# A change to a kernel

A Trainium2 kernel in raw Bass. Each change is traced through the code before it is run; then its result is given, and at the end why.

## The inputs

From the reference program:

~~~python
D_MODEL = 1024
BATCH = 1
SEQ = 256
DEPTH = 1
HEAD_DIM = 64
A_HEADS = 4
B_HEADS = 4
C_HEADS = 8
C_KV_HEADS = 2
A_W = A_HEADS * HEAD_DIM
B_W = B_HEADS * HEAD_DIM
C_QW = C_HEADS * HEAD_DIM
C_KVW = C_KV_HEADS * HEAD_DIM
N_BRANCH = 3
IN_SIZES = (A_W, A_W, A_W, B_W, B_W, B_W, B_HEADS, C_QW, C_KVW, C_KVW, D_MODEL, D_MODEL, D_MODEL)
IN_COLS = sum(IN_SIZES)
MOBA_BLOCK = 256
MOBA_TOPK = 3
Q_BLOCK = 128
WINDOW = 128
NUM_BUCKETS = 32
MAX_DISTANCE = 4096
D_FF = 2816
CONV_WIDTH = 3
EPS = 1e-6
NEG = -1e30
SCALE = HEAD_DIM ** -0.5
MEM_LEN = 256
D_MIX = D_MODEL
D_RWKV = D_MIX // 2
D_CONV = D_MIX - D_RWKV
RWKV_HEAD = 64
RWKV_HEADS = D_RWKV // RWKV_HEAD
CONV_WIDTH_2 = 31
DECAY_LORA = 64
AAA_LORA = 64
MV_LORA = 32
GATE_LORA = 128
XA_HEADS = 4
XA_HEAD_DIM = D_MODEL // XA_HEADS
D_FF_2 = -(-8 * D_MODEL // (3 * 256)) * 256
RMS_EPS = 1e-6
LN_EPS = 1e-5
GN_EPS = 64e-5
DECAY_SCALE = math.exp(-0.5)
N_RWKV_COLS = 3 * D_RWKV + DECAY_LORA + AAA_LORA + GATE_LORA
def setup_inputs(seed=0):
    out = dict(first_inputs(seed))
    for name, value in second_inputs(seed + 1).items():
        if name != "x":
            out[name + "_2"] = value
    return out
def setup_inputs(seed=0):
    import zlib
    import numpy as np
    out = dict(_drawn_inputs(seed))
    spreads = {}
    factors = {'sinks': 3.041, 'conv_b': 2.691, 'conv_ln_b_2': 4.463, 'k_k_2': 7.708, 'lnx_b_2': 5.841}
    for name, (base, spread) in spreads.items():
        noise = np.random.default_rng([zlib.crc32(name.encode()), seed]).standard_normal(out[name].shape)
        drawn = base * np.exp(spread * noise) if base else spread * noise
        out[name] = __import__('jax').numpy.asarray(drawn.astype(out[name].dtype))
    for name, factor in factors.items():
        out[name] = (out[name] * factor).astype(out[name].dtype)
    return out
~~~

## The kernel

This version passes the check below. Parts that the changes do not touch are left out, as marked.

~~~python
import itertools
import math
from contextlib import ExitStack
import numpy as np
import concourse.bass as bass
from concourse import mybir
F32 = mybir.dt.float32
F32R = mybir.dt.float32r
ALU = mybir.AluOpType
ACT = mybir.ActivationFunctionType
AX = mybir.AxisListType
P = 128
T = 256
TT = T // P
D = 1024
KD = D // P
HD = 64
D_FF = 2816
FT = D_FF // P
PAIRS = FT // 2
# ... lines 21 to 30 left out
RAW = 4
# ... lines 32 to 47 left out
FIRST_UNIT, _n = {}, 0
for _name, _count in STAGE_UNITS:
    FIRST_UNIT[_name] = _n
    _n += _count
UNIT_SIGNAL, _others = {}, 0
for _name, _count in STAGE_UNITS:
    for _i in range(_count):
# ... lines 55 to 60 left out
        if _slab is None:
            _others += 1
            UNIT_SIGNAL[FIRST_UNIT[_name] + _i] = ("out_ready", _others)
        else:
            UNIT_SIGNAL[FIRST_UNIT[_name] + _i] = ("slab_used", FIRST_SLAB[_name] + _slab + 1)
# ... lines 66 to 73 left out
FILL = {"ln1": 0, "merged": 1, "ln2": 2, "mem": 3, "g0": 4, "mixed": 5, "g2": 6, "xa": 7, "g4": 8}
# ... lines 75 to 81 left out
ACCS = {"w_o": 0, "down": 1, "out2": 2, "wo2": 3, "down2": 4}
X_READY = {"w_o": 0, "down": 2, "ln_f": 4, "y1": 6, "y3": 8, "y5": 10}
X_AT = {"w_o": (1, 2), "down": (3, 5), "ln_f": (4, 6), "y1": (7, 8), "y3": (9, 10)}
# ... lines 85 to 104 left out
IN2 = {"lora": 2, "gate": (5, 0), "value": (6, 1), "k": (3, 4), "r": (7, 8), "v": (9, 10)}
# ... lines 106 to 116 left out
def gate_place(i):
    stage = "gates_" + "abc"[i // 4]
    return FIRST_SLAB[stage] + i % 4, FIRST_UNIT[stage] + i % 4
def mem_place(i):
    stage, j = ("mem_a", i) if i < MEM_A else ("mem_b", i - MEM_A) if i < MEM_A + MEM_B else ("mem_c", i - MEM_A - MEM_B)
    return FIRST_SLAB[stage] + j, FIRST_UNIT[stage] + j + (stage == "mem_b" and j >= 2)
# ... lines 123 to 125 left out
SEMAPHORES = (
    "consts_in", "masks_ready", "x_in_0", "x_in_1", "small_in", "bias_rows_out", "bias_in", "row_gain_in", "norm_gain_in", "more_masks", "stat_set", "first_gain", "gain_spread", "first_hi", "first_lo", "mem_in", "y_out",
    "hi_ready", "lo_ready", "slab_used",
    "first_turned", "first_taps", "glu_out",
    "out_ready", "out_freed_0", "out_freed_1", "acc_ready", "acc_half", "half_sum", "half_bias",
    "sumsq_ready", "rms_ready", "xn_ready", "xt_ready", "hT_hi_ready", "hT_lo_ready", "x_ready",
    "dve_step",
    "fb_split", "bias_ps_ready", "bias_row_ready", "fb_ready", "z_ready", "e_ready",
# ... lines 134 to 140 stand in the diff
    "kksq_ready", "kksum_ready", "kkmax_ready", "kkrs_ready", "kkinv_ready", "kkb_ready", "rk_ready", "bonus_ready",
    "feat_ready", "r_scaled", "k_weighted", "tok_ready", "tok_evac", "prod1_ready", "prod1_evac", "pvec_in", "fb_hi", "bonus_evac", "vb_ready",
    "turned_ready", "z_mm", "l_mm", "z_st_ready", "tz_mm", "t_mm", "t_ready", "tt_ready",
    "mv_ready", "mv_evac", "r_mm", "r_evac", "u_mm", "u_evac", "s_mm", "s_ready", "y_mm", "y2_mm", "y2_evac", "ysum_ready",
    "gc_ready", "gsq_ready", "gvar_ready", "grs_ready", "ginv_ready", "gb_ready", "gain_ready", "y_final",
    "xs_ready", "xnegmax", "xprobs", "xnorm", "xpT_ready",
# ... lines 147 to 152 left out
        self.engine, self.semaphore, self.count, self.turn, self.per_turn = engine, semaphore, 0, None, 0
# ... lines 154 to 161 left out
def build(nc, x_in, mem_in, weights, fb_w, pairs_vec, vec_in, rows_in, masks_in, late_in, onehot_in, table_in,
          row_small, lora_in, bias_scratch, out):
    with ExitStack() as ctx:
        def sb(name, shape, dt=F32, where=ctx):
            return where.enter_context(nc.sbuf_tensor(name, shape, dt))
        sems = {name: ctx.enter_context(nc.semaphore(name)) for name in SEMAPHORES}
        raw_in = [ctx.enter_context(nc.semaphore(f"raw_in_{s}")) for s in range(RAW)]
        out_freed = [sems["out_freed_0"], sems["out_freed_1"]]
        ps = ctx.enter_context(nc.psum_tensor("ps", [P, 8, 512], F32))
        whole = ExitStack()
        raw = sb("raw", [P, RAW, SLAB], F32, whole)
        whole.close()
        w_lo = sb("w_lo", [P, RAW, SLAB], F32R)
        w_hi = sb("w_hi", [P, RAW, SLAB], F32R)
# ... lines 176 to 183 stand in the diff
        spare = sb("spare", [P, 512])
        row_gain = sb("row_gain", [P, D])
        pvec = sb("pvec", [P, PAIRS, 16])
        masks = sb("masks", [P, MASK_WIDTH])
        vec = sb("vec", [P, VECS])
        omu = sb("omu", [P, 14])
# ... lines 190 to 220 left out
        ub = sb("ub", [P, 2, 2, 2, T], F32, feed)
# ... lines 222 to 271 left out
        def bank(b):
            return ps[:, b, :]
# ... lines 274 to 278 left out
        def _(sp):
# ... lines 280 to 284 left out
            with sp.Fori(0, turns) as turn:
                for s in range(RAW):
                    sp.wait_ge(sems["slab_used"], turn * RAW + (s + 1))
                    src = weights[bass.ds(turn * RAW + (RAW + s), 1)].rearrange("a p n -> (a p) n")
                    sp.dma_start(raw[:, s, :], src).then_inc(raw_in[s], 16)
            for n in range((turns + 1) * RAW, SLABS):
                sp.wait_ge(sems["slab_used"], n - RAW + 1)
# ... lines 292 to 299 left out
        def _(pool):
# ... lines 301 to 329 left out
            pool.wait_ge(sems["slab_used"], FIRST_SLAB["w_o"])
# ... lines 331 to 337 left out
            pool.wait_ge(sems["g_lo_ready"], PAIRS)
# ... lines 339 to 347 left out
            pool.wait_ge(sems["hT_lo_ready"], KD * FILL["mixed"] + 4)
# ... lines 349 to 354 left out
        def _(act):
# ... lines 356 to 367 left out
            def sumsq(name, src, waits=None, between=None, tiles=range(TT)):
# ... lines 369 to 399 left out
            def unit(u, turn=0):
                signal, count = UNIT_SIGNAL[u]
                act.wait_ge(sems[signal], count + 4 * turn)
                return bank(u % 2)
            def evacuated(u, instruction):
                instruction.then_inc(out_freed[u % 2], 1)
            def wait_unit(u):
                act.wait_ge(out_freed[u % 2], u // 2 + 1)
# ... lines 408 to 492 left out
            for k in range(KD):
                act.wait_ge(sems["merged_ready"], k // 2 + 1)
                A(hT_hi[:, k, :], mg[:, k, :], ACT.Copy).then_inc(sems["hT_hi_ready"], 1)
# ... lines 496 to 503 left out
            def g_high(f, p, turn=0):
                act.wait_ge(sems["prod_ready"], PAIRS * f + p + 1 + 2 * turn)
                A(gT_hi[:, bass.ds(2 * p + 4 * turn, 2), :], ub[:, p % 2, 1, :, :],
                  ACT.Copy).then_inc(sems["g_hi_ready"], 1)
            def up_pair(p, turn=0):
                n, u = FIRST_SLAB["up"] + 2 * p, FIRST_UNIT["up"] + 2 * p
                for s in range(2):
# ... lines 511 to 515 left out
                    if s == 0 and p >= 2:
                        act.wait_ge(sems["g_lo_ready"], p - 1 + 2 * turn)
                    for c in range(2):
                        col = 4 * (2 * s + c)
                        A(ub[:, p % 2, s, c, :], src[:, c * T:(c + 1) * T], ACT.Identity,
                          bias=pvec[:, bass.ds(p + 2 * turn, 1), col + 3], scale=pvec[:, bass.ds(p + 2 * turn, 1), col + 2])\
                            .then_inc(sems["base_ready"], 1)
# ... lines 523 to 527 left out
                else:
                    act.wait_ge(out_freed[u % 2], u // 2 + 1 + 2 * turn)
                A(ub[:, p % 2, 0, :, :], ub[:, p % 2, 0, :, :], ACT.Silu).then_inc(sems["silu_ready"], 1)
# ... lines 531 to 575 left out
            def conv_out():
                act.wait_ge(sems["conv_mm"], 1)
                for i in range(4):
                    A(partial[:, i, :], bank(4 + i), ACT.Copy).then_inc(sems["conv_evac"], 1)
# ... lines 580 to 625 left out
                    A(rwide("P"), rwide("P"), ACT.Exp, scale=-DECAY_SCALE).then_inc(sems["decay_ready"], 1)
# ... lines 627 to 682 left out
            for t in range(4):
                A(hT_hi[:, t, :], cacc[:, t, :], ACT.Copy).then_inc(sems["hT_hi_ready"], 1)
            act.wait_ge(sems["gc_ready"], 1)
            for half in range(2):
                A(rwide("tmp")[:, half * 512:half * 512 + 512], bank(2 + half), ACT.Square).then_inc(sems["gsq_ready"], 1)
            act.wait_ge(sems["gvar_ready"], 1)
            A(rs[:, :], bank(FIRST_UNIT["mem_c"] % 2)[:, 0:T], ACT.Sqrt, scale=1.0 / HD, bias=m("gn_eps"))\
                .then_inc(sems["grs_ready"], 1)
            def acc_tile(name):
                return lambda t: (act.wait_ge(sems["acc_ready"], ACCS[name] + 1) if t == 0 else
                                  act.wait_ge(sems["slab_used"], ACC_END[name]))
            memory_until("gc")
            for t in range(4):
                act.wait_ge(sems["y_final"], t // 2 + 1)
                A(hT_hi[:, 4 + t, :], rt("kk", t), ACT.Copy).then_inc(sems["hT_hi_ready"], 1)
            splits(FIRST_SLAB["out2"] + 3)
            splits(FIRST_SLAB["mem_c"])
            root_table(1)
            sumsq("y1", lambda t: banks(4 + 2 * t, 2), acc_tile("out2"))
# ... lines 702 to 705 left out
            n0, u0, n_w = FIRST_SLAB["wq"], FIRST_UNIT["wq"], FIRST_SLAB["wo2"]
            def sumsq_acc(name, stage, t):
                sumsq(name, lambda t: banks(4 + 2 * t, 2), acc_tile(stage), tiles=(t,))
            def queries(h):
                evacuated(u0 + h, A(q2T[:, 2 * h:2 * h + 2, :].rearrange("p a n -> p (a n)"), unit(u0 + h), ACT.Copy,
# ... lines 711 to 717 left out
            def cross_transposed(h):
# ... lines 719 to 721 left out
                A(xpT[:, h % 2, :, :].rearrange("p a n -> p (a n)"), bank(CROSS_TURNED[h]), ACT.Copy)\
                    .then_inc(sems["xpT_evac"], 1)
            def cross_high(h):
                act.wait_ge(sems["xpv_ready"], h + 1)
                for j in range(2):
                    A(hT_hi[:, 2 * h + j, :], ps[:, CROSS_OUT[h], j * T:(j + 1) * T], ACT.Copy)\
# ... lines 728 to 733 left out
            for h in range(2):
# ... lines 735 to 738 left out
                if h == 0:
                    act.wait_ge(sems["slab_used"], n0 + 4)
# ... lines 741 to 748 left out
            splits(FIRST_SLAB["gu2"] - 1)
            root_table(0)
            sumsq_acc("y3", "wo2", 0)
            splits(FIRST_SLAB["gu2"])
            sumsq_tile("g4", "y3", 0)
            sumsq_acc("y3", "wo2", 1)
            fill_tile("g4", 0)
            sumsq_tile("g4", "y3", 1)
            fill_tile("g4", 1)
# ... lines 758 to 768 stand in the diff
                if p == 0:
# ... lines 770 to 777 stand in the diff
                gu_pair(p)
            with act.Fori(0, (PAIRS - 3) // 2) as turn:
                gu_pair(3, turn)
                gu_pair(4, turn)
            next_slab[0] = FIRST_SLAB["down2"] + 1 + AHEAD
            gu_high(PAIRS - 1)
# ... lines 784 to 787 left out
            A(tok[:, 1, 0, :], bank(6), ACT.Square, accum_out=stat[:, 40:41]).then_inc(sems["half_sum"], 1)
            act.wait_ge(sems["slab_used"], ACC_END["down2"])
            col = 4 * STATS["y5"] + 1
            A(tok[:, 1, 1, :], bank(7), ACT.Square, accum_out=stat[:, col:col + 1]).then_inc(sems["sumsq_ready"], 1)
# ... lines 792 to 796 left out
        def _(dve):
# ... lines 798 to 812 left out
            def unit(u, turn=0):
                signal, count = UNIT_SIGNAL[u]
                dve.wait_ge(sems[signal], count + 4 * turn)
                return bank(u % 2)
            def evacuated(u, instruction):
                instruction.then_inc(out_freed[u % 2], 1)
            def wait_unit(u, turn=0):
                dve.wait_ge(out_freed[u % 2], u // 2 + 1 + 2 * turn)
# ... lines 821 to 840 left out
            def fill_part(name, t, half, place):
                dve.wait_ge(sems["hT_hi_ready"], KD * FILL[name] + 2 * place + 2)
                ks, cols = slice(4 * half, 4 * half + 4), slice(t * P, (t + 1) * P)
                V.tensor_tensor(hT_lo[:, ks, cols], bank(transposed_half(t, half)).rearrange("p (k n) -> p k n", k=4),
                                hT_hi[:, ks, cols].bitcast(F32), ALU.subtract).then_inc(sems["hT_lo_ready"], 2)
# ... lines 846 to 902 left out
            def maxima(g):
                kind, _ = HEAD_GROUPS[g]
                dve.wait_ge(sems["scores_freed"], 2 * g + 2)
                both = ast[:, 56:88].rearrange("p (q h) -> p q h", q=TT)[:, :, 4 * g:4 * g + 4]
# ... lines 907 to 918 left out
                V.tensor_scalar(neg, both, -1.0, None, ALU.mult).then_inc(sems["negmax_ready"], 1)
# ... lines 920 to 945 left out
            V.tensor_tensor_scan(out=forget[:, 3, :], data0=m("ones_all")[0:4, 0:1].broadcast_to([4, T]), data1=forget[:, 2, :],
                                 initial=0.0, op0=ALU.mult, op1=ALU.add).then_inc(sems["cum_row_ready"], 1)
# ... lines 948 to 972 left out
            def gated(branch, q):
                u = FIRST_UNIT["proj_" + "abc"[branch]] + q
                gate = sig[:, 8 * branch + 2 * q:8 * branch + 2 * q + 2, :].rearrange("p a n -> p (a n)")
# ... lines 976 to 979 left out
            def merged(branch, q):
                part = mg[:, 2 * q:2 * q + 2, :].rearrange("p a n -> p (a n)")
                wait_unit(FIRST_UNIT["proj_" + "abc"[branch]] + q)
# ... lines 983 to 1019 left out
            def add_acc(name, tiles=range(TT)):
                for t in tiles:
                    if t == 0:
                        dve.wait_ge(sems["acc_ready"], ACCS[name] + 1)
                    else:
                        dve.wait_ge(sems["slab_used"], ACC_END[name])
                    V.tensor_tensor(x[:, t, :], x[:, t, :], banks(4 + 2 * t, 2), ALU.add).then_inc(sems["x_ready"], 1)
# ... lines 1027 to 1036 left out
            def g_low(f, p, turn=0):
                dve.wait_ge(sems["g_hi_ready"], PAIRS * f + p + 1 + 2 * turn)
                src = bank(6).rearrange("p (a n) -> p a n", a=2) if f and p == 0 else ub[:, p % 2, 1, :, :]
                V.tensor_tensor(gT_lo[:, bass.ds(2 * p + 4 * turn, 2), :], src,
                                gT_hi[:, bass.ds(2 * p + 4 * turn, 2), :].bitcast(F32), ALU.subtract)\
                    .then_inc(sems["g_lo_ready"], 1)
            def up_pair(p, turn=0):
                n, u = FIRST_SLAB["up"] + 2 * p, FIRST_UNIT["up"] + 2 * p
                for s in range(2):
# ... lines 1046 to 1050 left out
                    dve.wait_ge(sems["base_ready"], 4 * p + 2 * s + 2 + 8 * turn)
# ... lines 1052 to 1074 left out
                dve.wait_ge(sems["silu_ready"], p + 1 + 2 * turn)
                V.tensor_tensor(ub[:, p % 2, 1, :, :], ub[:, p % 2, 0, :, :], ub[:, p % 2, 1, :, :], ALU.mult)\
                    .then_inc(sems["prod_ready"], 1)
# ... lines 1078 to 1142 left out
            for i in range(11):
# ... lines 1144 to 1149 left out
                if i in IN2["value"]:
# ... lines 1151 to 1153 left out
                    gate = rwide("tmp")[:, half * 512:half * 512 + 512]
                    dst = gate if i == 1 else glu[:, 2 * half:2 * half + 2, TAPS - 1:]
                    if i != 1:
                        gate, src = (a.rearrange("p (a n) -> p a n", a=2) for a in (gate, src))
# ... lines 1158 to 1169 left out
                        do(V.tensor_tensor_scan(out=rt("P", t), data0=m("scan"), data1=rt("w", t), initial=0.0,
                                                op0=ALU.mult, op1=ALU.add))
# ... lines 1172 to 1189 left out
                    do(V.tensor_copy(pc[:, :, :], r4("P")[:, :, CHUNK - 1:T:CHUNK]))
# ... lines 1191 to 1267 left out
            for c in range(CHUNKS):
# ... lines 1269 to 1272 left out
                for e in range(2):
                    turned = turned_rows(c, e)
# ... lines 1275 to 1317 left out
            V.tensor_tensor(rwide("w"), rwide("w"), banks(6, 2), ALU.add).then_inc(sems["ysum_ready"], 1)
# ... lines 1319 to 1330 left out
            for half in range(2):
# ... lines 1332 to 1334 left out
                do(V.tensor_tensor(rwide("kk")[:, span], rwide("kk")[:, span], bank(2 + half), ALU.mult))
                settle()
                dve.wait_ge(sems["vb_ready"], 1)
                V.tensor_tensor(rwide("kk")[:, span], rwide("kk")[:, span], rwide("v")[:, span], ALU.add)\
                    .then_inc(sems["y_final"], 1)
            for t in range(4):
                dve.wait_ge(sems["y_final"], t // 2 + 1)
                fill_low(FILL["mixed"], 4 + t, rt("kk", t))
            splits(n_o + 2)
            def add_normed(name, gain, between=None, parts=1, tiles=range(TT)):
                dve.wait_ge(sems["row_gain_in"], 16 * (gain + 1))
                for t in tiles:
                    dve.wait_ge(sems["sumsq_ready"], STAT_AT[name, t])
                    do(V.tensor_tensor(xn[:, t, :], banks(4 + 2 * t, 2), row_gain[:, :], ALU.mult))
                    if t and between:
                        between()
                    inverse = inverse_rms(name, t)
                    for part in range(parts):
                        cols = slice(part * D // parts, (part + 1) * D // parts)
                        V.scalar_tensor_tensor(out=x[:, t, cols], in0=xn[:, t, cols], scalar=inverse, in1=x[:, t, cols],
                                               op0=ALU.mult, op1=ALU.add).then_inc(sems["x_ready"], 1)
# ... lines 1356 to 1360 left out
            n0, n_w = FIRST_SLAB["wq"], FIRST_SLAB["wo2"]
            splits(n0 + 2)
            def cross_max(h):
                dve.wait_ge(sems["xs_ready"], h + 1)
                do(V.tensor_reduce(cst[:, 2 * h:2 * h + 2], bank(2 + h % 2).rearrange("p (q n) -> p q n", q=TT), AX.X,
# ... lines 1366 to 1369 left out
            def cross_low(h):
                dve.wait_ge(sems["hT_hi_ready"], KD * FILL["xa"] + 2 * h + 2)
                for j in range(2):
                    fill_low(FILL["xa"], 2 * h + j, ps[:, CROSS_OUT[h], j * T:(j + 1) * T])
# ... lines 1374 to 1395 left out
            splits(n_w + 3)
            cross_low(3)
            splits(FIRST_SLAB["gu2"] - 1)
            add_normed("y3", 2, tiles=(0,))
            splits(FIRST_SLAB["gu2"])
            normed("g4", (0,), 2)
# ... lines 1402 to 1417 stand in the diff
                gu_pair(3, turn)
                gu_pair(4, turn)
            next_slab[0] = FIRST_SLAB["down2"] + 1 + AHEAD
            g_low(1, PAIRS - 1)
            splits(SLABS - 1)
            add_normed("y5", 3, parts=2, tiles=(0,))
            dve.wait_ge(sems["half_sum"], 1)
            V.tensor_scalar(stat[:, 41:42], stat[:, 40:41], 1.0 / D, EPS, ALU.mult, ALU.add).then_inc(sems["half_bias"], 1)
            for half in range(2):
# ... lines 1427 to 1429 left out
                do(V.tensor_tensor(xn[:, 1, cols], bank(6 + half), row_gain[:, cols], ALU.mult))
            inverse = inverse_rms("y5", 1)
            for half in range(2):
                cols = slice(half * 512, half * 512 + 512)
                V.scalar_tensor_tensor(out=x[:, 1, cols], in0=xn[:, 1, cols], scalar=inverse, in1=x[:, 1, cols],
                                       op0=ALU.mult, op1=ALU.add).then_inc(sems["x_ready"], 1)
        @block.tensor
        def _(pe):
            mm = nc.tensor.matmul
            def slab(n, turn=0):
                pe.wait_ge(sems["lo_ready"], n + 1 + SLABS_PER_TURN * turn)
                return w_hi[:, n % RAW, :], w_lo[:, n % RAW, :]
            def used(instruction):
                instruction.then_inc(sems["slab_used"], 1)
            def bank_free(u, turn=0):
                if u >= 2:
                    pe.wait_ge(out_freed[u % 2], u // 2 + 2 * turn)
            def operand(fill, k):
                pe.wait_ge(sems["hT_lo_ready"], KD * fill + k + 1)
            def three(dst, left, right, first, last):
                mm(dst, left[0], right[0], start=first, stop=False)
                mm(dst, left[0], right[1], start=False, stop=False)
                return mm(dst, left[1], right[0], start=False, stop=last)
            def features(n, u, fill, turn=0, tiles=2, between=None):
                bank_free(u, turn)
                hi, lo = slab(n, turn)
                for c in range(tiles):
                    if c and between:
                        between()
                    for k in range(KD):
                        if fill is not None and c == 0:
                            operand(fill, k)
# ... lines 1462 to 1467 stand in the diff
                hi, lo = slab(n)
                for c in range(2):
                    for k in range(KD):
                        w = slice(k * T + c * P, k * T + (c + 1) * P)
                        last = three(ps[:, u % 2, c * T:(c + 1) * T], (hi[:, w], lo[:, w]),
                                     (hT_hi[:, k, :], hT_lo[:, k, :]), k == 0, k == KD - 1)
                        if c == 1 and k == KD - 1:
                            used(last)
                        yield
            def unit_done(instruction):
                instruction.then_inc(sems["out_ready"], 1)
# ... lines 1479 to 1494 left out
            def first_features(n, u, waits):
                bank_free(u)
                hi, lo = w_hi[:, n % RAW, :], w_lo[:, n % RAW, :]
                for c in range(2):
                    for half in range(2):
                        for left, right in ((hi, hT_hi), (hi, hT_lo), (lo, hT_hi)):
                            if c == 0:
                                waits(half, left is lo, right is hT_lo)
                            for k in range(4 * half, 4 * half + 4):
                                w = slice(k * T + c * P, k * T + (c + 1) * P)
                                last = mm(ps[:, u % 2, c * T:(c + 1) * T], left[:, w], right[:, k, :],
                                          start=(k == 0 and left is hi and right is hT_hi), stop=(k == KD - 1 and left is lo))
                used(last)
            def first_slab(stage, name):
# ... lines 1509 to 1511 left out
                def ready(half, low_weights, low_rows):
                    if not low_weights:
                        pe.wait_ge(sems["hT_lo_ready" if low_rows else "hT_hi_ready"], KD * FILL[name] + 6 + 2 * half)
                first_features(FIRST_SLAB[stage], FIRST_UNIT[stage], ready)
            def token_products(name, left, ready, then=None, together=1, halves=False):
                n0, count = FIRST_SLAB[name], dict(STAGE_SLABS)[name]
                def product(i, t):
                    hi, lo = slab(n0 + i)
                    by_half = halves and t == 1 and i == count - 1
                    for one, other in itertools.product(range(2), range(2)):
                        half, kk = (one, other) if by_half else (other, one)
                        k = 2 * i + kk
                        a = [part[:, k, t * P:(t + 1) * P] for part in left]
                        w = slice(kk * D + half * 512, kk * D + half * 512 + 512)
                        last = three(bank(4 + 2 * t + half), a, (hi[:, w], lo[:, w]), k == 0, k == 2 * count - 1)
                        if by_half and (half, kk) == (0, 1):
                            last.then_inc(sems["acc_half"], 1)
                    if t == 1:
                        used(last)
                    elif i == count - 1:
                        last.then_inc(sems["acc_ready"], 1)
                for i in range(count - together):
                    ready(i)
                    for t in range(TT):
                        product(i, t)
                    if then:
                        then(i)
                for t in range(TT):
                    for i in range(count - together, count):
                        if t == 0:
                            ready(i)
                        product(i, t)
            def token_half(stage, name, s, t, between=None):
                n, u, place = FIRST_SLAB[stage] + s, FIRST_UNIT[stage] + s, KD * FILL[name] + 4 * t
                hi, lo = slab(n)
                dst, cols = ps[:, u % 2, t * T:(t + 1) * T], slice(t * P, (t + 1) * P)
                for part, rights in ((hT_hi, (hi, lo)), (hT_lo, (hi,))):
                    for k in range(KD):
                        if s == 0 and k % 4 == 0:
                            pe.wait_ge(sems["hT_hi_ready" if part is hT_hi else "hT_lo_ready"], place + 2 * (k // 4) + 2)
# ... lines 1552 to 1570 left out
            def turn_up(s):
                u = FIRST_UNIT["up"] + s
                pe.wait_ge(out_freed[u % 2], u // 2 + 1)
                turn_first(ub[:, 1, s, :, :].rearrange("p a n -> p (a n)"), bank(6 + s))
            def turn_in2():
                u = FIRST_UNIT["in2"] + 1
                pe.wait_ge(out_freed[u % 2], u // 2 + 1)
                turn_first(rwide("tmp")[:, 512:1024], bank(7))
            def turn_gu2():
                u = FIRST_UNIT["gu2"] + 1
                pe.wait_ge(out_freed[u % 2], u // 2 + 1)
                turn_first(ub[:, 0, 1, :, :].rearrange("p a n -> p (a n)"), bank(6))
            def token_narrow(n, u, first, width, between=None):
                hi, lo = slab(n)
# ... lines 1585 to 1602 left out
            def first_ready(half, low_weights, low_rows):
# ... lines 1604 to 1607 left out
                else:
                    pe.wait_ge(sems["hT_hi_ready"], KD * FILL["ln1"] + 4 * half + 4)
# ... lines 1610 to 1641 left out
            def scores(g, after):
                kind, _ = HEAD_GROUPS[g]
                pe.wait_ge(out_freed[after % 2], after // 2 + 1)
                pe.wait_ge(sems["scores_freed"], 2 * g)
                for pair in range(2):
                    qtile, ktile = {"A": (pair, 2 + pair), "B": (4 + pair, 6 + pair), "C": (8 + 2 * (g - 2) + pair, 12)}[kind]
# ... lines 1648 to 1661 left out
            def weighted_values(o):
# ... lines 1663 to 1666 left out
                for t, cols in enumerate((slice(0, T), slice(T, 384))):
                    for i in range(2):
                        col = {"A": 128 * pair + 64 * i, "B": 256 + 128 * pair + 64 * i, "C": 512 + 64 * i}[HEAD_GROUPS[g][0]]
                        last = mm(ps[64 * i:64 * i + 64, 6 + o % 2, t * P:T], v_tok[:, t, col:col + 64],
# ... lines 1671 to 1697 left out
            def gate_slab(i, between=None):
                n, u = gate_place(i)
                used(features(n, u, None, between=between))
            def project(branch):
                stage, depth = "proj_" + "abc"[branch], (2, 2, 4)[branch]
                n, u, width = FIRST_SLAB[stage], FIRST_UNIT[stage], (D, D, 512)[branch]
                for q in range(4):
                    if q == 0 or branch == 2 and q == 2:
                        hi, lo = slab(n + q // 2)
                    bank_free(u + q)
                    at = q % 2 if branch == 2 else q
                    for c in range(2):
                        for k in range(depth):
                            w = slice(k * width + (2 * at + c) * P, k * width + (2 * at + c + 1) * P)
                            last = three(ps[:, (u + q) % 2, c * T:(c + 1) * T], (hi[:, w], lo[:, w]),
                                         (oT_hi[:, 2 * branch + k, :], oT_lo[:, 2 * branch + k, :]), k == 0, k == depth - 1)
                    used(last) if UNIT_SIGNAL[u + q][0] == "slab_used" else unit_done(last)
# ... lines 1715 to 1722 left out
                gate_slab(i)
            gate_slab(7, transposed(3))
            values(3)
            pe.wait_ge(sems["oT_lo_ready"], 4)
            project(1)
            for i in range(8, 12):
# ... lines 1729 to 1746 stand in the diff
                if i == 5:
                    for u in (FIRST_UNIT["mem_a"] - 2, FIRST_UNIT["mem_a"] - 1):
                        pe.wait_ge(out_freed[u % 2], u // 2 + 1)
                    transpose_memory()
                pe.wait_ge(sems["g_lo_ready"], i + 1)
            def memory_slab(i):
                n, u = mem_place(i)
                bank_free(u)
                hi, lo = slab(n)
                for c in range(2):
                    for k in range(KD):
                        part = slice(c * P, (c + 1) * P)
                        if i < 4:
                            w = slice(k * T + c * P, k * T + (c + 1) * P)
                            left, right = (hi[:, w], lo[:, w]), (hTm_hi[:, k, :], hTm_lo[:, k, :])
                        else:
                            w = slice(k * T, (k + 1) * T)
                            left, right = (hTm_hi[:, k, part], hTm_lo[:, k, part]), (hi[:, w], lo[:, w])
                        last = three(ps[:, u % 2, c * T:(c + 1) * T], left, right, k == 0, k == KD - 1)
                        if c == 1 and k == KD - 1:
                            used(last)
                        yield
            token_products("down", gT, down_ready, together=2)
            operand(FILL["mem"], KD - 1)
# ... lines 1771 to 1776 left out
            def loras():
# ... lines 1778 to 1780 left out
                def product(i, rows, j, t):
                    return mm(banks(2 + 2 * i, 2)[:, t * T:(t + 1) * T], lora_w[rows, j, t * P:(t + 1) * P],
# ... lines 1783 to 1790 left out
            def head_rows(b, name, signal):
                for t in range(4):
                    last = mm(ps[32 * t:32 * t + 32, b, 0:T], m("heads"), rt(name, t), start=True, stop=True)
                last.then_inc(sems[signal], 1)
            def spread(b, signal):
                for t in (0, 2, 1, 3):
                    rows = slice(64 * (t // 2), 64 * (t // 2) + 64)
                    last = mm(banks(b, 2)[:, t * T:(t + 1) * T], m("spread")[rows, t * P:(t + 1) * P], rs[rows, :],
# ... lines 1799 to 1807 left out
            def convolution():
                pe.wait_ge(sems["taps_ready"], PE_TILES)
                u = FIRST_UNIT["in2"] + IN2["value"][0]
                pe.wait_ge(out_freed[u % 2], u // 2 + 1)
# ... lines 1812 to 1919 left out
            for level in range(1, LEVELS):
                pe.wait_ge(sems["t_ready"], 2 * level)
                blockwise(2, LT, stacked(T_st), 1, 0, "z_mm")
                if level == 1:
                    for u in (u0 + 9, u0 + 10):
                        pe.wait_ge(out_freed[u % 2], u // 2 + 1)
# ... lines 1926 to 1932 left out
                else:
                    pe.wait_ge(sems["rk_ready"], 1)
                    for t in range(4):
                        last = mm(banks(4, 2)[:, t * T:(t + 1) * T], ones_head, rt("Pprev", t), start=True, stop=True)
# ... lines 1937 to 1948 left out
            for c in range(CHUNKS):
                mt, rows = c // 2, chunk_rows(c)
                for t, e in heads:
                    at = (2 * t + e) * 64
                    last = mm(ps[turned_rows(c, e), 6 + e, (4 * mt + t) * 64:(4 * mt + t + 1) * 64],
# ... lines 1954 to 1957 left out
            for c in range(CHUNKS):
                mt, rows = c // 2, chunk_rows(c)
                chunk = slice(c * CHUNK, (c + 1) * CHUNK)
                if c > 0:
# ... lines 1962 to 1964 left out
                    for t, e in heads:
                        last = mm(ps[turned_rows(c, e), 2 + e, t * 64:(t + 1) * 64], rt("kk", t)[64 * e:64 * e + 64, chunk],
# ... lines 1967 to 1970 left out
                for t, e in heads:
                    turned = turned_rows(c, e)
                    last = mm(ps[rows, 4 + e, T + t * 64:T + (t + 1) * 64], tt_st[turned, 8 * e + 2 * t + mt, :],
                              r_side[turned, e, t, :], start=True, stop=True)
                last.then_inc(sems["u_mm"], 1)
                if c > 0:
                    for t, e in heads:
                        er = slice(64 * e, 64 * e + 64)
                        last = mm(ps[er, 2 + e, T + t * CHUNK:T + (t + 1) * CHUNK], state[er, c % 2, t, :],
# ... lines 1980 to 1983 left out
                if c < CHUNKS - 1:
                    for t, e in heads:
                        at, er = (2 * t + e) * 64, slice(64 * e, 64 * e + 64)
                        mm(ps[er, 5, t * HD:(t + 1) * HD], tok[rows, 1, mt, at:at + 64], tok[rows, 0, mt, at:at + 64],
                           start=True, stop=False)
                        last = mm(ps[er, 5, t * HD:(t + 1) * HD], tok[rows, 2, mt, at:at + 64], u_side[rows, e, t, :],
                                  start=False, stop=True)
                    last.then_inc(sems["s_mm"], 1)
                for t, e in heads:
                    at, er, u = (2 * t + e) * 64, slice(64 * e, 64 * e + 64), 8 * e + 2 * t + mt
                    dst = banks(6, 2)[er, t * T + c * CHUNK:t * T + (c + 1) * CHUNK]
                    mm(dst, tok[rows, 0, mt, at:at + 64], by_kr[rows, u, :], start=True, stop=False)
                    last = mm(dst, u_side[rows, e, t, :], by_br[rows, u, :], start=False, stop=True)
# ... lines 1997 to 2000 left out
            for t in range(4):
                last = mm(banks(2, 2)[:, t * T:(t + 1) * T], m("center"), rt("w", t), start=True, stop=True)
            last.then_inc(sems["gc_ready"], 1)
            fill("gc")
            bank_free(FIRST_UNIT["mem_c"])
            pe.wait_ge(sems["gsq_ready"], 2)
            head_rows(FIRST_UNIT["mem_c"] % 2, "tmp", "gvar_ready")
            def out_ready(i):
                if i == 1:
# ... lines 2010 to 2016 stand in the diff
            def query_slab(i):
                used(features(n0 + i, u0 + i, None))
            def cross_scores(h):
                pe.wait_ge(out_freed[(u0 + h) % 2], (u0 + h) // 2 + 1)
                if h >= 2:
                    pe.wait_ge(sems["xprobs"], 2 * (h - 1))
                for qt in range(TT):
                    for j in range(2):
                        last = mm(ps[:, 2 + h % 2, qt * T:(qt + 1) * T], q2T[:, 2 * h + j, qt * P:(qt + 1) * P],
# ... lines 2026 to 2034 left out
            def cross_values(h):
                pe.wait_ge(sems["xpT_evac"], h + 1)
                for j in range(2):
                    for mt in range(TT):
                        last = mm(ps[:, CROSS_OUT[h], j * T:(j + 1) * T], vm[:, mt, (2 * h + j) * P:(2 * h + j + 1) * P],
# ... lines 2040 to 2051 left out
            cross_scores(3)
            cross_transposes(2)
            def cross_ready(i):
                operand(FILL["xa"], 3 if i == 0 else 2 * i + 1)
            def cross_next(i):
                if i < 2:
# ... lines 2058 to 2064 stand in the diff
    j, i = np.arange(P)[:, None], np.arange(P)[None, :]
    same = j // CHUNK == i // CHUNK
    parts = {"ident": j == i, "ones_head": same, "ones_all": np.ones((P, P))}
    c = np.arange(CHUNK)[None, :]
    parts["strict_st"], parts["incl_st"], parts["ident_st"] = j % CHUNK < c, j % CHUNK <= c, j % CHUNK == c
    blocked = np.where(i <= j, 0.0, NEG)
# ... lines 2071 to 2093 left out
def kernel(**inputs):
# ... lines 2095 to 2105 left out
    up, gu = columns(v["w_up"][0]), columns(v["w_gu_2"][0])
    in2 = columns(v["w_in_first_2"])
    kv, gates = columns(v["wkv_2"][0]), columns(w_in[:, 2308:])
    def interleaved(slabs):
        return slabs.reshape(2, PAIRS, P, SLAB).transpose(1, 0, 2, 3).reshape(2 * PAIRS, P, SLAB)
    weights = np.concatenate([
        columns(w_in[:, 0:1536]), columns(w_in[:, 2052:2308]), columns(qc), gates[0:4],
        rows(v["w_pa"][0]), gates[4:8], rows(v["w_pb"][0]), gates[8:12], w_pc.transpose(2, 1, 0, 3).reshape(2, P, SLAB), rows(v["w_o"][0]),
        interleaved(up), rows(v["w_down"][0]),
# ... lines 2115 to 2118 left out
    pairs_vec = taps.reshape(4, 2, PAIRS, 2, P).transpose(4, 2, 1, 3, 0).reshape(P, PAIRS, 16)
# ... lines 2120 to 2144 left out
~~~

## The check

Each version is built for the chip and then run in the instruction-level simulator with its race detector on. The run must end, and the outputs must be finite and agree with the reference within bounds. A version can fail by a data race, a semaphore race, a deadlock, NaN or inf, wrong values, a read of memory that it has not written, or a refusal by the build. The simulator fills memory that was never written with NaN and refuses most reads of bytes that still belong to an earlier tile.

## Change 1, to the kernel above

~~~diff
--- before.py
+++ after.py
@@ -134,7 +134,7 @@
     "log1p_ready", "cum_row_ready", "cum_row_out", "cum_in", "cum_ready", "cum_tok_ready", "forget_ready", "scores_ready", "scores_freed",
     "negmax_ready", "probs_ready", "sink_ready", "norm_ready", "pT_ready", "pT_evac", "pv_ready",
     "oT_hi_ready", "oT_lo_ready", "merged_ready",
-    "base_ready", "silu_ready", "prod_ready", "g_hi_ready", "g_lo_ready",
+    "base_ready", "gate_silu", "gated_value", "silu_ready", "prod_ready", "g_hi_ready", "g_lo_ready",
     "late_in", "taps_ready", "shift_base", "conv_mm", "conv_evac", "conv_sum", "conv_dve", "cacc_ready", "cmean_ready",
     "csq_ready", "cn_ready", "csilu_ready",
     "lora_in", "lora_ready", "lora_out", "logw_ready", "cum2_ready", "decay_ready", "kk_ready",
@@ -176,8 +176,8 @@
         x = sb("x", [P, TT, D])
         xn = sb("xn", [P, TT, D])
         shared = ExitStack()
-        hT_hi = sb("hT_hi", [P, KD, T], F32R, shared)
-        hT_lo = sb("hT_lo", [P, KD, T], F32R, shared)
+        hT = sb("hT", [P, 2, KD, T], F32R, shared)
+        hT_hi, hT_lo = hT[:, 0, :, :], hT[:, 1, :, :]
         shared.close()
         tok = sb("tok", [P, 3, TT, 512])
         state = sb("state", [P, 2, 4, HD])
@@ -758,11 +758,14 @@
             def gu_pair(p, turn=0):
                 n, u = FIRST_SLAB["gu2"] + 2 * p, FIRST_UNIT["gu2"] + 2 * p
                 split(n + 1 + AHEAD, turn)
-                src = unit(u, turn)
-                if p >= 2:
-                    act.wait_ge(sems["g_lo_ready"], PAIRS + p - 1 + 2 * turn)
-                A(ub[:, p % 2, 0, :, :].rearrange("p a n -> p (a n)"), src, ACT.Silu).then_inc(out_freed[u % 2], 1)
-                if p > 0:
+                gate = ub[:, p % 2, 0, :, :].rearrange("p a n -> p (a n)")
+                if p == 0:
+                    A(gate, unit(u, turn), ACT.Silu).then_inc(out_freed[u % 2], 1)
+                else:
+                    if p >= 2:
+                        act.wait_ge(sems["g_lo_ready"], PAIRS + p - 1 + 2 * turn)
+                    act.wait_ge(out_freed[u % 2], u // 2 + 1 + 2 * turn)
+                    A(gate, gate, ACT.Silu).then_inc(sems["gate_silu"], 1)
                     gu_high(p - 1, turn)
                 split(n + 2 + AHEAD, turn)
             def gu_high(p, turn=0):
@@ -770,8 +773,7 @@
                     act.wait_ge(sems["first_turned"], 4)
                     src = bank(6).rearrange("p (a n) -> p a n", a=2)
                 else:
-                    u = FIRST_UNIT["gu2"] + 2 * p + 1
-                    act.wait_ge(out_freed[u % 2], u // 2 + 1 + 2 * turn)
+                    act.wait_ge(sems["gated_value"], p + 2 * turn)
                     src = ub[:, p % 2, 1, :, :]
                 A(gT_hi[:, bass.ds(2 * p + 4 * turn, 2), :], src, ACT.Copy).then_inc(sems["g_hi_ready"], 1)
             for p in range(3):
@@ -1402,16 +1404,27 @@
             add_normed("y3", 2, lambda: fill_tile("g4", 0), tiles=(1,))
             normed("g4", (1,), 2)
             fill_tile("g4", 1)
+            def gu_sum(p, s, u, turn):
+                dve.wait_ge(sems["slab_used"], UNIT_SIGNAL[u][1] + 4 * turn)
+                both = ps[:, u % 2:u % 2 + 3:2, :]
+                evacuated(u, V.tensor_reduce(ub[:, p % 2, s, :, :], both.rearrange("p c (h n) -> p c n h", h=2), AX.X, ALU.add))
             def gu_pair(p, turn=0):
                 n, u = FIRST_SLAB["gu2"] + 2 * p, FIRST_UNIT["gu2"] + 2 * p
                 split(n + 1 + AHEAD, turn)
                 if p > 0:
                     g_low(1, p - 1, turn)
+                    gu_sum(p, 0, u, turn)
                 split(n + 2 + AHEAD, turn)
-                src = unit(u + 1, turn)
-                wait_unit(u, turn)
-                evacuated(u + 1, V.tensor_tensor(ub[:, p % 2, 1, :, :].rearrange("p a n -> p (a n)"),
-                                                 ub[:, p % 2, 0, :, :].rearrange("p a n -> p (a n)"), src, ALU.mult))
+                gate, value = (ub[:, p % 2, s, :, :].rearrange("p a n -> p (a n)") for s in range(2))
+                if p == 0:
+                    src = unit(u + 1, turn)
+                    wait_unit(u, turn)
+                    evacuated(u + 1, V.tensor_tensor(value, gate, src, ALU.mult))
+                else:
+                    dve.wait_ge(sems["gate_silu"], p + 2 * turn)
+                    gu_sum(p, 1, u + 1, turn)
+                    wait_unit(u + 1, turn)
+                    V.tensor_tensor(value, gate, value, ALU.mult).then_inc(sems["gated_value"], 1)
             for p in range(3):
                 gu_pair(p)
             with dve.Fori(0, (PAIRS - 3) // 2) as turn:
@@ -1462,6 +1475,18 @@
                         w = slice(k * T + c * P, k * T + (c + 1) * P)
                         last = three(ps[:, u % 2, c * T:(c + 1) * T], (hi[:, w], lo[:, w]),
                                      (hT_hi[:, k, :], hT_lo[:, k, :]), k == 0, k == KD - 1)
+                return last
+            def doubled(n, u, turn=0, between=None):
+                bank_free(u, turn)
+                hi, lo = slab(n, turn)
+                for c in range(2):
+                    if c and between:
+                        between()
+                    dst = ps[:, u % 2 + 2 * c, :]
+                    for k in range(KD):
+                        w = slice(k * T + c * P, k * T + (c + 1) * P)
+                        mm(dst, hi[:, w], hT[:, :, k, :], start=(k == 0), stop=False)
+                        last = mm(dst[:, T:2 * T], lo[:, w], hT_hi[:, k, :], start=False, stop=(k == KD - 1))
                 return last
             def features_in_steps(n, u):
                 bank_free(u)
@@ -1729,18 +1754,24 @@
                 gate_slab(i)
             pe.wait_ge(sems["oT_lo_ready"], 8)
             project(2)
-            hT = (hT_hi, hT_lo)
-            token_products("w_o", hT, lambda i: operand(FILL["merged"], 2 * i + 1), together=2)
+            hT_parts = (hT_hi, hT_lo)
+            token_products("w_o", hT_parts, lambda i: operand(FILL["merged"], 2 * i + 1), together=2)
             def feed_loop(name, norm):
                 n0, u0 = FIRST_SLAB[name], FIRST_UNIT[name]
                 transposes(norm, 0)
                 first_pair(name, norm, (lambda: turn_up(0)) if name == "up" else None)
                 for j in range(2, 6):
                     turned = {("up", 2): lambda: turn_up(1), ("gu2", 3): turn_gu2}.get((name, j))
-                    used(features(n0 + j, u0 + j, None, between=turned))
+                    if name == "up":
+                        used(features(n0 + j, u0 + j, None, between=turned))
+                    else:
+                        used(doubled(n0 + j, u0 + j, between=turned))
                 with pe.Fori(0, (PAIRS - 3) // 2) as turn:
                     for j in range(6, 10):
-                        used(features(n0 + j, u0 + j, None, turn))
+                        if name == "up":
+                            used(features(n0 + j, u0 + j, None, turn))
+                        else:
+                            used(doubled(n0 + j, u0 + j, turn))
             gT = (gT_hi, gT_lo)
             feed_loop("up", "ln2")
             def down_ready(i):
@@ -2010,7 +2041,7 @@
                     pe.wait_ge(sems["ginv_ready"], 1)
                     spread(2, "gb_ready")
                 operand(FILL["mixed"], 2 * i + 1)
-            token_products("out2", hT, out_ready)
+            token_products("out2", hT_parts, out_ready)
             memory_slabs(8 - MEM_C, 8, "g2", ())
             n0, u0 = FIRST_SLAB["wq"], FIRST_UNIT["wq"]
             first_slab("wq", "g2")
@@ -2058,7 +2089,7 @@
                     cross_values(2 + i)
                 if i == 0:
                     cross_transposes(3)
-            token_products("wo2", hT, cross_ready, cross_next, together=2)
+            token_products("wo2", hT_parts, cross_ready, cross_next, together=2)
             feed_loop("gu2", "g4")
             token_products("down2", gT, lambda i: pe.wait_ge(sems["g_lo_ready"], PAIRS + i + 1), together=2, halves=True)
 def shape_constants():
~~~

### Trace

1. The hunks, in order.
- Semaphore list: adds `gate_silu` and `gated_value`.
- Buffers: `hT_hi` and `hT_lo` become the two halves of one `hT` [P, 2, KD, T] F32R, with the same total bytes.
- ACT `gu_pair`: for p = 0 it still takes the gate from PSUM. For p >= 1 it waits `out_freed[u % 2]`, runs Silu in place on `ub[:, p%2, 0]`, increments `gate_silu`, then calls `gu_high(p - 1)`.
- ACT `gu_high`: for p >= 1 it waits `gated_value` instead of `out_freed`.
- DVE: new `gu_sum` reduces banks u%2 and u%2+2 into `ub`. `gu_pair` calls it for the gate after `g_low`, and for the value after a `gate_silu` wait. The product increments `gated_value`.
- PE: new `doubled` writes 512 columns into banks u%2 and u%2+2, and `feed_loop("gu2")` uses it for j >= 2.
- The tuple `hT` is renamed `hT_parts` in `w_o`, `out2` and `wo2`.

2. `hT` layout. Each half is KD*T = 2048 F32R elements, 8 KiB per partition, and the halves follow each other as two back-to-back tensors would. `hT[:, :, k, :]` is [P, 2, 256] with steps 2048 and 1, so 512 moving columns, which is the limit. The three printed `token_products` calls that took the tuple now take `hT_parts`. `gT` is its own tuple. Nothing here changes addresses or space in a way that matters.

3. Arithmetic of `doubled`. For c = 0, u%2 = 0, `dst` is bank 0. `mm(dst, hi, hT[:, :, k, :], start=(k == 0))` puts hi*hi in columns 0:256 and hi*lo in 256:512. Then `mm(dst[:, T:2*T], lo[:, w], hT_hi[:, k, :], start=False)` adds lo*hi to the upper half. The start at k = 0 clears and sets bits for the whole bank, so the second product accumulates. Is the missing stop on columns 0:256 a fault? `last_mm` behaves as flag 0 according to the Trainium skill's PSUM page, so the values are right. How a simulator treats an unstopped group is not stated there.

4. Shapes of `gu_sum`. `ps[:, u % 2:u % 2 + 3:2, :]` gives banks {0, 2} or {1, 3}. Rearranged to "p c n h" it is [P, 2, 256, 2] with steps 1024, 1, 256 in elements after dim 0. Reducing X gives [P, 2, 256], the shape of `ub[:, p%2, s, :, :]`. It is one PSUM input with fp32 SBUF output, which VectorE may read and write. The sum of the two halves is the same three-term product as before.

5. Banks 2 and 3 between PE and DVE. `doubled` starts with `bank_free(u, turn)`, which waits for unit u-2. `evacuated(u, ...)` sits on the reduce that reads both banks, so one increment covers both. The reader waits `slab_used` for unit u, incremented on the last matmul of c = 1. From j = 4 on, reuse is ordered. For j = 2 the former users of bank 2 include cross scores and perhaps the g4 transposes. The placement helper and `first_pair` are among the left-out lines, so this entry stays unjudged.

6. New semaphore counts. `gate_silu` is incremented once per p >= 1: 1 after p = 1, 2 after p = 2, and 3+2*turn, 4+2*turn in the loop. The DVE wait is p + 2*turn, which matches. `gated_value` likewise reaches p + 2*turn. `gu_high(2, turn)`, called from p = 3, waits 2 + 2*turn, the product of the preceding pair. The final `gu_high(10)` waits 10, and pairs 1..10 give 10. The thresholds are sound as numbers; their placement in program order still needs following.

7. Run ACT and DVE over p = 0. ACT takes the gate from PSUM with Silu and increments `out_freed[u % 2]` to u//2 + 1 for u = U = FIRST_UNIT["gu2"]. There is no `gu_high` call for p = 0. DVE skips `g_low`, waits unit U+1 and the gate, multiplies, and increments `out_freed[(U+1) % 2]`. Both then move to p = 1.

8. Run DVE at p = 1, u = U+2. The order is `split`, `g_low(1, p - 1, turn)`, `gu_sum(p, 0, u, turn)`. `g_low(1, 0)` begins with `dve.wait_ge(sems["g_hi_ready"], PAIRS * f + p + 1 + 2 * turn)` = 11 + 0 + 1 = 12. The up stage supplies 11, one per pair. The twelfth comes from ACT's `gu_high(0)`, through `.then_inc(sems["g_hi_ready"], 1)`.

9. Run ACT at p = 1. In the else branch, p >= 2 is false, so the next line is `act.wait_ge(out_freed[u % 2], u // 2 + 1 + 2 * turn)` with u = U+2, needing U//2 + 2. Pair 0's gate left that semaphore at U//2 + 1. `gu_high(p - 1, turn)`, here `gu_high(0)`, stands after this wait and after the Silu.

10. Who supplies the missing count? Unit U+2 is evacuated for p = 1 only by `gu_sum(1, 0, u, turn)` on DVE, whose `evacuated(u, V.tensor_reduce(...))` gives U//2 + 2. That call stands behind `g_low(1, 0)` in DVE's stream. ACT waits for DVE's gate sum, DVE waits for ACT's `gu_high(0)`, and each increment is behind the other's wait.

11. Could something else open the cycle? `turn_gu2` on PE feeds `first_turned`, which `gu_high(0)` waits for, but ACT never gets that far. U+1 and U+3 use the other parity, so they cannot raise this semaphore. The `split` calls signal `hi_ready` and `lo_ready`, not these two. In the old code ACT's gate Silu read PSUM directly after `unit(u, turn)`, dependent only on PE at p = 1, so `gu_high(0)` followed and `g_low(1, 0)` could pass. The removed `src = unit(u, turn)` is what closed no cycle there. An in-order stream gives neither engine a way round its wait.

12. Would later pairs behave differently? At p = 2, ACT additionally waits `g_lo_ready` PAIRS+1, given by `g_low(1, 0)`, then the gate sum of pair 2, which on DVE stands behind `g_low(1, 1)`, which needs `gu_high(1)`, which ACT has behind that same gate wait. The same knot recurs in every pair, loop turns included, but the first pair already stops the run.

13. PE goes on until `bank_free` for unit U+4, needing out_freed at (U+4)//2 = U//2 + 2, and stops as well. `down2` never runs and `y_out` never finishes.

14. Weighing: the arithmetic, shapes and counts hold, with banks 2 and 3 at j = 2 and the absent stop on the lower half unresolved. The ACT/DVE cycle at gu2 pair 1 does not depend on timing or data. The forecast is that the run hangs there on every schedule.

Verdict before the run: it deadlocks (chance of passing: 3 in 100).

### Result

The version deadlocked.

~~~text
DeadlockException: Deadlock detected!
simulate(): machine quiescent with 12 timeline(s) still parked — deadlock:
  Core 0: DVE waits for ACT, ACT waits for DVE.
  The program has branches, so an instruction said to be still to come may never run.
  Core 0: DVE is stuck at I-2268 (TensorTensor, kernel.py:1042): g_hi_ready (Sem168) is 11 and must be >= 12. ACT I-975 (Activation, kernel.py:778) would add 1, but comes 1 instruction after I-973, where ACT is stuck; 4 more instructions would add to it.
  Core 0: ACT is stuck at I-973 (Activation, kernel.py:768): out_freed_0 (Sem124) is 41 and must be >= 42. DVE I-2270 (TensorReduce, kernel.py:1410) would add 1, but comes 1 instruction after I-2268, where DVE is stuck; 3 more instructions would add to it.
  Core 0: SP is stuck at I-8371 (FusedRegOps, just before kernel.
~~~

## Trying a fix

Step 10 found this cycle: DVE's `g_low(1, 0)` has `g_hi_ready` 11, needs 12; ACT's in-place gate Silu has `out_freed_0` 41, needs 42. The SP line is cut. Summing before `g_low` supplies 42 and keeps the Silu ahead of `gu_high`; moving `gu_high` would also serve.

~~~diff
--- before.py
+++ after.py
@@ -1413,6 +1413,6 @@
                 split(n + 1 + AHEAD, turn)
                 if p > 0:
+                    gu_sum(p, 0, u, turn)
                     g_low(1, p - 1, turn)
-                    gu_sum(p, 0, u, turn)
                 split(n + 2 + AHEAD, turn)
                 gate, value = (ub[:, p % 2, s, :, :].rearrange("p a n -> p (a n)") for s in range(2))
~~~

The gate sum needs only PE's unit, so ACT gets its count and reaches `gu_high(p - 1)`, whose `gated_value` comes from the previous pair. Overwriting `ub[:, p % 2, 0]` is ordered by `g_low(1, p - 2)` in the previous pair, and no count changes. The trace left two open points: banks 2 and 3 at j = 2, where the left-out waits likely suffice, and the lower half of `doubled` without a stop. A pass is likelier than not. Chance of passing: 80 in 100.

The patched version passed the check.

The pass confirms that the swap closes the cycle. It keeps banks u%2 and u%2+2 and the missing stop, and both pass in the simulator; the patched version was not run on a chip. The forecast guessed at left-out waits. Its order "by `g_low(1, p - 2)`" exists only from p = 2. The forecast also names banks 2 and 3 at j = 2, but unit U+2 has even parity (the message names `out_freed_0`), so j = 2 writes banks 0 and 2 and bank 3 is first written at j = 3. The swap cures the fault: ACT keeps `gu_high(p - 1)` behind the Silu that waits for the gate sum, so `g_low(1, p - 1)` cannot run before that sum in any case.

## Why change 1 failed

The rule comes from the code and the message: two in-order streams hang when each has the increment that the other waits for behind its own wait. Before the change ACT's gate Silu at p = 1 read PSUM after a wait on PE alone. From p = 2 it also waited for `g_lo_ready`, which DVE gives in the previous pair, so nothing that DVE has behind `g_low(1, p - 1)` stood ahead of `gu_high(p - 1)`.

A chip would hang too (not run): the Trainium skill's PSUM page gives ScalarE and VectorE strict FIFO queues, and its page on debugging hangs lists unsatisfiable semaphore waits as a cause.

The trace in hindsight. Steps 8 to 10 decided it, and the message agrees with their counts. Those of steps 6, 12 and 13 recompute the same.

Step 11 took `turn_gu2` feeding `first_turned` from left-out lines; the cycle does not need it. Step 8's supply of 11 is confirmed by the message.

Step 14 is wrong to put both banks 2 and 3 at j = 2: bank 3 is first written at j = 3, and step 5 did not ask about its former users. Step 5 left bank 2 at j = 2 open, and step 3 the missing stop. The deadlock did not settle the missing stop. The patched version keeps both the banks and the missing stop and passes, so the simulator finds no race or wrong value in either.

To carry over. When a step is made to wait for a result from another engine, list both streams in program order and check that the other engine's producer is not behind a wait fed by something later in the first stream, starting with the first trip that takes the new branch.
